# A change to a kernel

A Trainium2 kernel in raw Bass. Each change is traced through the code before it is run; then its result is given, and at the end why.

## The inputs

From the reference program:

~~~python
D_MODEL = 1024
BATCH = 1
SEQ = 1024
DEPTH = 1
DEC_BATCH = 8
DEC_SEQ = 1
PAST_LEN = 8192
PAGE_SIZE = 128
N_MEM = 256
D_MIX = D_MODEL
D_CONV = D_MIX // 2
D_GLA = D_MIX - D_CONV
CONV_W = 31
GLA_HEADS = 4
GLA_DK = D_GLA // 2 // GLA_HEADS
GLA_DV = D_GLA // GLA_HEADS
GLA_RANK = 16
GLA_TAU = 16.0
GLA_CHUNK = 16
XA_HEADS = 4
XA_HD = D_MODEL // XA_HEADS
D_FF = 4 * D_MODEL
EPS = 1e-6
D_IN = 2 * D_CONV + 2 * GLA_HEADS * GLA_DK + GLA_HEADS * GLA_DV + D_GLA + GLA_RANK
kernel_name = 'hybrid_conformer_gla_xattn_decoder_step'
_drawn_inputs = setup_inputs
def setup_inputs(seed: int = 0) -> dict:
    key = jax.random.key(seed)
    ks = jax.random.split(key, 32)
    f32 = jnp.float32
    def nrm(k, shape, scale):
        return scale * jax.random.normal(k, shape, f32)
    return {
        'x_prompt': nrm(ks[0], (BATCH, SEQ, D_MODEL), 1.0),
        'x_sample': nrm(ks[1], (DEC_BATCH, DEC_SEQ, D_MODEL), 1.0),
        'cache_conv': nrm(ks[2], (DEPTH, DEC_BATCH, CONV_W - 1, D_CONV), 0.5),
        'state_gla': nrm(ks[3], (DEPTH, DEC_BATCH, GLA_HEADS, GLA_DK, GLA_DV), 1.0),
        'cache_mem_k': nrm(ks[4], (DEPTH, DEC_BATCH, N_MEM, XA_HEADS, XA_HD), 1.0),
        'cache_mem_v': nrm(ks[5], (DEPTH, DEC_BATCH, N_MEM, XA_HEADS, XA_HD), 1.0),
        'mem_prompt': nrm(ks[6], (BATCH, N_MEM, D_MODEL), 1.0),
        'norm_mix_g': 1.0 + nrm(ks[7], (DEPTH, D_MODEL), 0.02),
        'w_in': nrm(ks[8], (DEPTH, D_MODEL, D_IN), D_MODEL ** -0.5),
        'w_alpha': nrm(ks[9], (DEPTH, GLA_RANK, GLA_HEADS * GLA_DK), GLA_RANK ** -0.5),
        'b_alpha': nrm(ks[10], (DEPTH, GLA_HEADS * GLA_DK), 0.1),
        'w_dw': nrm(ks[11], (DEPTH, CONV_W, D_CONV), CONV_W ** -0.5),
        'b_dw': nrm(ks[12], (DEPTH, D_CONV), 0.02),
        'conv_ln_g': 1.0 + nrm(ks[13], (DEPTH, D_CONV), 0.02),
        'conv_ln_b': nrm(ks[14], (DEPTH, D_CONV), 0.02),
        'gla_norm_g': 1.0 + nrm(ks[15], (DEPTH, GLA_DV), 0.02),
        'w_out': nrm(ks[16], (DEPTH, D_MIX, D_MODEL), D_MIX ** -0.5),
        'norm_xa_g': 1.0 + nrm(ks[17], (DEPTH, D_MODEL), 0.02),
        'mem_norm_g': 1.0 + nrm(ks[18], (DEPTH, D_MODEL), 0.02),
        'w_xq': nrm(ks[19], (DEPTH, D_MODEL, D_MODEL), D_MODEL ** -0.5),
        'w_xk': nrm(ks[20], (DEPTH, D_MODEL, D_MODEL), D_MODEL ** -0.5),
        'w_xv': nrm(ks[21], (DEPTH, D_MODEL, D_MODEL), D_MODEL ** -0.5),
        'w_xo': nrm(ks[22], (DEPTH, D_MODEL, D_MODEL), D_MODEL ** -0.5),
        'norm_ffn_g': 1.0 + nrm(ks[23], (DEPTH, D_MODEL), 0.02),
        'w_up': nrm(ks[24], (DEPTH, D_MODEL, D_FF), D_MODEL ** -0.5),
        'w_down': nrm(ks[25], (DEPTH, D_FF, D_MODEL), D_FF ** -0.5),
        'final_g': 1.0 + nrm(ks[26], (D_MODEL,), 0.02),
    }
def setup_inputs(seed=0):
    import zlib
    import numpy as np
    out = dict(_drawn_inputs(seed))
    spreads = {}
    factors = {'b_dw': 3.599,
     'conv_ln_g': 5.849,
     'conv_ln_b': 7.665,
     'gla_norm_g': 6.857,
     'norm_xa_g': 8.0,
     'mem_norm_g': 2.897,
     'norm_ffn_g': 3.363,
     'final_g': 2.745}
    for name, (base, spread) in spreads.items():
        noise = np.random.default_rng([zlib.crc32(name.encode()), seed]).standard_normal(out[name].shape)
        drawn = base * np.exp(spread * noise) if base else spread * noise
        out[name] = __import__('jax').numpy.asarray(drawn.astype(out[name].dtype))
    for name, factor in factors.items():
        out[name] = (out[name] * factor).astype(out[name].dtype)
    return out
~~~

## The kernel

This version passes the check below. Parts that the changes do not touch are left out, as marked.

~~~python
from contextlib import ExitStack
import concourse.bass as bass
from concourse import mybir
F32 = mybir.dt.float32
F32R = mybir.dt.float32r
I8 = mybir.dt.int8
ALU = mybir.AluOpType
ACT = mybir.ActivationFunctionType
AX = mybir.AxisListType.X
P = 128
D = 1024
KT = D // P
SEQ = 1024
NS = 8
T = NS + SEQ
NB = 3
CB = T // NB
MEM = 256
EPS = 1e-6
DC = 512
CT = DC // P
CW = 31
H = 4
# ... lines 24 to 27 left out
C = 128
NC_ = SEQ // C
# ... lines 30 to 46 left out
N_UNITS = 2 * (len(LEVELS) + 1)
UNIT_PLACE = [(I_V + u // 2, 1 + u % 2) for u in range(N_UNITS - 2)] + [(I_R + 3, 0), (I_R + 3, 1)]
LAST_BLOCK = NB - 1
END_BLOCKS = [(0, NS + 3 * P), (NS + 3 * P, 3 * P), (NS + 6 * P, 2 * P)]
END_GROUPS = [None, [NS + P * i for i in (3, 4, 5)], [NS + P * i for i in (6, 7)]]
END_ROOT = [None, 0, 3]
SLOTS = {}
for _g in range(4):
    SLOTS.setdefault((PLACE["kv", 9 + 2 * _g] + (1, 1, 2, 1)[_g], LAST_BLOCK), []).append(("mv", _g))
for _j in range(2 * NB):
    SLOTS.setdefault((T_IN + I_C, 1), []).append(("z", _j))
for _m in range(4):
    for _g in range(3):
        SLOTS.setdefault((PLACE["in", I_V + _m + 1], _g), []).append(("v", _m, _g))
for _u, (_i, _b) in enumerate(UNIT_PLACE):
# ... lines 62 to 69 stand in the diff
for _h in range(H):
    UNITS += [("s", _h, _p) for _p in range(4)]
    if _h < 2:
        UNITS.append(("k", _h, 0))
UNITS += [("k", 2, 0), ("k", 3, 0)]
UNIT_AT = {u: n for n, u in enumerate(UNITS)}
EXPS = [0]
for _u in UNITS:
    EXPS.append(EXPS[-1] + (2 if _u[0] == "s" else 1))
TAPS = [(m, w) for m in range(CT) for w in range(CW) if m < CT - 1 or w >= POOL_TAPS]
G_MEM, G_MIX, G_XA, G_FF, G_FIN = 0, 8, 16, 24, 32
P_BDW, P_LNG, P_LNB, P_GLAG, P_BAL = 40, 44, 48, 52, 53
P_WDW = 55
NPAR = P_WDW + CT * CW
def build(nc, a, o):
    names = ExitStack()
    with names:
        base = (nc.sbuf_base + 31) // 32 * 32
        def at(name, offset, shape, dt=F32):
            return nc.alloc_sbuf_tensor_at(name, shape, dt, offset=base + offset)
        def sem(name):
            return names.enter_context(nc.semaphore(name))
# ... lines 92 to 110 left out
        ones = at("ones", o1 + 512, [P, P])
# ... lines 112 to 132 left out
        o_sm = o_r + H * T * 4
# ... lines 134 to 140 left out
        r_t = at("r_t", o_u, [P, H, CW - 1 + SEQ])
# ... lines 142 to 146 left out
        w_more = at("w_more", o_u, [P, 2, KT, P])
        x_in = at("x_in", o_y, [P, KT, T])
        m_op = at("m_op", o_v, [P, KT, 2, MEM], F32R)
        m_raw = at("m_raw", o_r, [P, KT, MEM])
        mvt = at("mvt", o_r + 2 * T * 4, [P, 2, 2, MEM])
        m_out = at("m_out", o_r + 3 * T * 4, [P, 2, 2, MEM])
        msq = at("msq", o_z, [P, KT, MEM])
        tap_terms = at("tap_terms", o_v, [P, 3, SEQ])
        acc_split = at("acc_split", o_tmp, [P, 2, T], F32R)
        ones_high = at("ones_high", o2 - MEM * 4, [P, P], F32R)
        smp_prod = rstd[:, 0:NS * CW]
        v_feat = [conv_in[:, 0, 0:T], conv_in[:, 1, 0:T]]
        ln_sum = rstd[:, :]
        ln_sq = [tmp[:, 0, :], conv_in[:, 3, 0:T], tmp[:, 0, :]]
        sc_t = at("sc_t", o_r, [P, 2, NC_, 2, C])
# ... lines 162 to 168 stand in the diff
        o_strip = walpha_mask
        o_sample = small[:, 160:192]
        sample_norm = small[:, 80:112]
        vb = [acc[:, 0:NS * DV], at("vb1", o_cs, [P, NS * DV])]
        ox = o1 + SPLIT
        k_op = at("k_op", ox, [P, 2, 2, 2, MEM], F32R)
        v_op = at("v_op", ox + 8192, [P, 2, 2, 2, MEM], F32R)
        ex = at("ex", ox + 16384, [P, NC_, MEM])
        ex_smp = at("ex_smp", ox + 24576, [P, H, MEM])
        qzs = at("qzs", ox + 28672, [P, 2, 2, NS, 33])
        assert 28672 + 2 * 2 * NS * 33 * 4 <= KT * T * 4
        cache_a = [at(f"cache_a{i}", (4 + 2 * i) * 2 * T * 4, [P, NS, 2 * MEM]) for i in range(2)]
        cache_b = [at(f"cache_b{i}", o1 + 16384 * i, [P, NS, 2 * MEM]) for i in range(4)]
        key_slot = lambda h: cache_a[h] if h < 2 else cache_b[h - 2]
        value_slot = lambda h: (h + 2) % 4
        o_smp = at("o_smp", o_acc, [P, D])
        pz = at("pz", o_tmp, [P, 2, 2, NS, 33])
        PS = [names.enter_context(nc.psum_tensor(f"ps{i}", [P, NB, 512], F32)) for i in range(2)]
# ... lines 187 to 207 left out
        conv_low = sem("conv_low")
# ... lines 209 to 213 left out
        ones_ready = sem("ones_ready")
# ... lines 215 to 252 left out
        conv_normed = sem("conv_normed")
        conv_silu = sem("conv_silu")
        scores_zeroed = sem("scores_zeroed")
        chunk_kv = sem("chunk_kv")
        decays_ready = sem("decays_ready")
        state_ready = sem("state_ready")
        gla_out = sem("gla_out")
        sample_kq_ready = sem("sample_kq_ready")
        q_strip_zeroed = sem("q_strip_zeroed")
        q_strip_ready = sem("q_strip_ready")
        v_spilled = sem("v_spilled")
        v_broadcast = sem("v_broadcast")
        sample_kv = sem("sample_kv")
        sample_state = sem("sample_state")
        sample_out_read = sem("sample_out_read")
        sample_squared = sem("sample_squared")
# ... lines 269 to 274 stand in the diff
        x_reloaded = [sem("x_reloaded0"), sem("x_reloaded1"), sem("x_reloaded2")]
        x_spilled = sem("x_spilled")
        q_block_done = sem("q_block_done")
        q_evicted = sem("q_evicted")
        q_high = sem("q_high")
        q_low = sem("q_low")
        k_raw_loaded = sem("k_raw_loaded")
        v_raw_loaded = sem("v_raw_loaded")
        k_high_done = sem("k_high_done")
        k_low_done = sem("k_low_done")
        v_high_done = sem("v_high_done")
        v_low_done = sem("v_low_done")
        scores_ready = sem("scores_ready")
        max_ready = sem("max_ready")
        exp_ready = sem("exp_ready")
        probs_ready = sem("probs_ready")
# ... lines 291 to 322 left out
        NR = NC_ // 2
        def round_cols(t3, r, par_):
            return t3[:, :, NS + 2 * C * r:NS + 2 * C * (r + 1)].rearrange("p (a b) n -> p a b n", b=2)[:, :, par_, :]
        def by_head(v):
            return v.rearrange("p (h s) -> p h s", h=H)
# ... lines 328 to 339 left out
        def wait_read(eng, name):
            _, b, n = misc(name)
            eng.wait_ge(misc_free[b], n + 1)
# ... lines 343 to 370 left out
        go_bank = [[PS[1][:, 0, :], PS[1][:, 1, :]], [PS[1][:, 2, :], PS[0][:, 2, :]]]
# ... lines 372 to 376 left out
        def _(sp):
            sp.dma_start(par[:, :], a["par"]).then_inc(params_loaded, 16)
            def load_w(t, slot, wait=True):
# ... lines 380 to 385 left out
                dst = raw(t) if isinstance(t, int) else w_raw[:, slot, :, :]
                sp.dma_start(dst, src).then_inc(w_loaded[t % 4 if early else slot], 16)
# ... lines 388 to 403 left out
            for t in range(4, T_XO + 3):
# ... lines 405 to 426 left out
                if t == T_OUT + 2:
                    sp.wait_ge(v_spilled, 16)
                    wait_full(sp, ("unit", N_UNITS - 1, 1))
                    for pair in range(2):
                        for par_ in range(2):
                            h = 2 * pair + par_
                            sp.dma_start(vb[pair][DK * par_:DK * (par_ + 1), :].rearrange("p (s v) -> p s v", s=NS),
                                         v_spill[:, h * DV:(h + 1) * DV].unsqueeze(0).broadcast_to([DK, NS, DV])
                                         ).then_inc(v_broadcast, 16)
                    wait_full(sp, ("kt", 3))
# ... lines 437 to 439 left out
                    sp.wait_ge(gla_square, 2 * NR)
# ... lines 441 to 443 left out
                    sp.wait_ge(gla_gated, H)
# ... lines 445 to 459 left out
                for h in range(1, H):
# ... lines 461 to 497 left out
        def _(gp):
# ... lines 499 to 505 left out
            link(gp.memset(ones[:, :], 1.0))
            link(gp.affine_select(out=ident[:, :], in_=ident[:, :], compare_op=ALU.not_equal, fill=1.0,
# ... lines 508 to 510 left out
            def masks():
# ... lines 512 to 514 left out
                link(gp.affine_select(out=even, in_=even, compare_op=ALU.is_equal, fill=0.0,
                                      base=0, pattern=[[-2, C // 2], [0, 1]], channel_multiplier=1))
                for l, s in enumerate(LEVELS):
                    even, odd = even_odd(mask[:, l + 1, :], s)
                    link(gp.memset(even, 0))
                    nb = C // (2 * s)
                    link(gp.affine_select(out=odd, in_=odd, compare_op=ALU.is_ge, fill=0.0,
                                          base=0, pattern=[[-2 * s, nb], [0, s]], channel_multiplier=1))
                    link(gp.affine_select(out=odd, in_=odd, compare_op=ALU.is_ge, fill=0.0,
# ... lines 524 to 532 left out
            def tap_adds(w0, w1):
                dst = conv_y[:, CT - 1, NS:T]
                for w in range(w0, w1):
# ... lines 536 to 538 left out
                    gp.tensor_tensor(dst, dst, tap_terms[:, w % 3, :], ALU.add).then_inc(tap_added, 1)
            def decay_tree():
                gp.wait_ge(a_ready, 1)
                for s in LEVELS:
# ... lines 543 to 547 left out
                    if s < C // 2:
                        o_ = 2 * SEQ - 2 * SEQ // s
                        dst = a_products[:, o_:o_ + SEQ // s].rearrange("p (a n) -> p a n", a=2)
                    else:
                        dst = small[:, 0:16].rearrange("p (a c) -> p a c", a=2)
                    link(gp.tensor_tensor(dst, v[:, :, :, 0], v[:, :, :, 1], ALU.mult))
                gp.engine_nop().then_inc(tree_ready, 1)
            def lo(t, slot):
# ... lines 556 to 560 left out
                for k in (0, KT // 2):
                    part = slice(k, k + KT // 2)
                    src = raw(t)[:, part, :] if isinstance(t, int) else w_raw[:, slot, part, :]
                    gp.tensor_tensor(split(t, slot)[:, 1, part, :], src,
                                     split(t, slot)[:, 0, part, :].bitcast(F32), ALU.subtract).then_inc(w_low_done, 1)
# ... lines 566 to 595 left out
            for par_ in range(2):
                rows = slice(DK * par_, DK * (par_ + 1))
                link(gp.tensor_copy(q_strip[rows, :, :, 6 + par_], q_t[rows, :, 0:NS]))
                link(gp.tensor_tensor(qd_strip[rows, :, :, 6 + par_], q_t[rows, :, 0:NS],
# ... lines 600 to 606 left out
            for m in range(CT):
                gp.wait_ge(operand_high, 16 + m + 1)
                gp.tensor_tensor(a_op[:, m, 1, :], conv_y[:, m, :], a_op[:, m, 0, :].bitcast(F32), ALU.subtract).then_inc(conv_low, 1)
            wait_full(gp, ("smp", 0))
# ... lines 611 to 624 left out
        def _(act):
# ... lines 626 to 631 left out
            def w_high(t, slot, count=None):
# ... lines 633 to 644 left out
                act.activation(split(t, slot)[:, 0, :, :], src, ACT.Copy).then_inc(w_high_done, 1)
            def acc_high(need):
                act.wait_ge(squares_summed, need)
                act.activation(acc_split[:, 0, :], acc[:, :], ACT.Copy).then_inc(acc_high_done, 1)
# ... lines 649 to 661 left out
            for k in range(KT):
                if k % 4 == 0:
                    act.wait_ge(m_part[k // 4], 16)
                act.activation(m_op[:, k, 0, :], m_raw[:, k, :], ACT.Copy,
# ... lines 666 to 668 left out
            act.activation(msq[:, :, :], m_raw[:, :, :], ACT.Square).then_inc(square_done, 1)
# ... lines 670 to 674 left out
            def square(src, dst_first, j, n0):
                if j == 0:
                    act.activation(acc[:, :], src, ACT.Square).then_inc(square_done, 1)
                else:
                    if j >= 3:
                        act.wait_ge(squares_summed, n0 + j - 1)
                    act.activation(tmp[:, j % 2, :], src, ACT.Square).then_inc(square_done, 1)
            def square_x(k):
                if k % 2 == 0:
                    act.wait_ge(x_part[k // 2], 16)
                if k == 0:
                    act.activation(pcols(1), cols(x_in[:, 0, :]), ACT.Square).then_inc(square_done, 1)
# ... lines 687 to 693 left out
            def x_high(k):
# ... lines 695 to 697 left out
                act.activation(a_op[:, k, 0, :], x_in[:, k, :], ACT.Copy).then_inc(operand_high, 1)
            def read(name, src, dst, **kw):
                bank, b, _ = misc(name)
                wait_full(act, name)
                act.activation(dst, src(bank), ACT.Copy, **kw).then_inc(misc_free[b], 1)
# ... lines 703 to 739 left out
            def evict(i, b):
# ... lines 741 to 745 left out
                if 0 <= ic < 8 and ic % 2 == 0:
                    m = ic // 2
                    if b == 0:
# ... lines 749 to 751 left out
                        act.activation(conv_smp[:, m, :, CW - 1], bank[:, 0:NS], ACT.Copy).then_inc(sample_value_read, 1)
                        act.activation(conv_in[:, m, CW - 1:CW - 1 + CB - NS], bank[:, NS:CB], ACT.Copy).then_inc(signal, 1)
                    else:
                        c0 = CW - 1 - NS + b * CB
                        act.activation(conv_in[:, m, c0:c0 + CB], bank, ACT.Copy).then_inc(signal, 1)
# ... lines 757 to 761 left out
                elif i == I_A:
                    act.activation(a_lr[:, cols_], bank, ACT.Copy).then_inc(signal, 1)
                elif i < I_Q:
                    if i == I_K and b == 0:
                        act.wait_ge(operand_low, 16)
                    act.activation(k_t[:, i - I_K, cols_], bank, ACT.Copy).then_inc(signal, 1)
                elif i < I_V:
                    act.activation(q_t[:, i - I_Q, cols_], bank, ACT.Copy, scale=DK ** -0.5).then_inc(signal, 1)
                elif i < I_R:
# ... lines 771 to 776 left out
                    act.activation(v_feat[m % 2][:, cols_], bank, ACT.Copy).then_inc(signal, 1)
# ... lines 778 to 793 left out
            def v_read(m, g):
# ... lines 795 to 797 left out
                if g < 2:
                    src = PS[1][:, 2, :].rearrange("p (c n) -> p c n", c=4)
                    dst = v_tok[:, 4 * g:4 * g + 4, m * P:(m + 1) * P]
                else:
                    src = PS[1][0:NS, 2, 0:P]
                    dst = v_smp[:, m * P:(m + 1) * P]
                act.activation(dst, src, ACT.Copy).then_inc(v_read_done, 1)
            def scaled_tap(w):
# ... lines 806 to 815 left out
                act.activation(tap_terms[:, w % 3, :], src, ACT.Copy, scale=t_).then_inc(tap_scaled, 1)
            def q_copy(u):
# ... lines 818 to 826 left out
                for par_ in range(2):
                    rows = slice(DK * par_, DK * (par_ + 1))
                    dst = qz[pair][rows, :].rearrange("p (c a n s) -> p c a n s", c=NC_, a=2, s=s_)[:, :, par_, :, :]
                    src = even_odd(q_t[rows, pair, NS:T], s_)[0 if l == 0 else 1].rearrange("p (c n) s -> p c n s", c=NC_)
                    act.activation(dst, src, ACT.Copy).then_inc(q_copied, 1)
            def block_select(u):
                l, pair, s = unit(u)
                for g in range(2):
                    bank, b, _ = misc(("unit", u, g))
                    wait_full(act, ("unit", u, g))
                    dst = sc_t[:, pair, 4 * g:4 * g + 4, :, :].rearrange("p c a (n e s) -> p (c a) n e s", e=2, s=s)
                    src = bank[:, :].rearrange("p (x n s) -> p x n s", x=8, s=s)
                    for n_ in range(C // (2 * s)):
                        rows = slice(2 * s * n_, 2 * s * n_ + s)
                        ins = act.activation(dst[rows, :, n_, 1, :], src[rows, :, n_, :], ACT.Copy)
                        if n_ == C // (2 * s) - 1:
# ... lines 843 to 849 left out
            def key_read(g):
                read(("kt", g), lambda b: b[:, :].rearrange("p (c a n) -> p c a n", c=2, a=2), k_in[:, 2 * g:2 * g + 2, :, :])
            for i in range(N_IN):
                for b in range(NB):
# ... lines 854 to 871 left out
                    if (i, b) == (I_C + 1, 0):
# ... lines 873 to 875 left out
                        act.activation(small[:, 16:32].rearrange("p (a s) -> p a s", a=2), la[:, :, 0:NS],
                                       ACT.Copy).then_inc(decays_ready, 1)
# ... lines 878 to 890 left out
                    if (i, b) in ((I_R + 2, 1), (I_R + 2, 2)):
                        for m in ((0, 1, 2), (3,))[b - 1]:
                            act.wait_ge(centered, m + 1)
                            if m == 3:
                                act.wait_ge(centered_summed, 2)
                            act.activation(ln_sum if m == 0 else ln_sq[m - 1], conv_y[:, m, :], ACT.Square).then_inc(centered_square, 1)
                    if (i, b) == (I_R + 3, 1):
                        act.activation(small[:, 130:131], small[:, 128:129], ACT.Ln)
                        act.wait_ge(var_ready, 1)
                        link(act.activation(cols(ln_sum), pcols(1), ACT.Ln, bias=small[:, 128:129], scale=1.0 / DC))
                        act.activation(pcols(1), cols(ln_sum), ACT.Exp, scale=-0.5).then_inc(ln_scale_ready, 1)
            def silu(m):
                act.wait_ge(conv_normed, m + 1)
                act.activation(conv_y[:, m, :], conv_y[:, m, :], ACT.Silu, bias=par[:, P_LNB + m:P_LNB + m + 1],
                               scale=par[:, P_LNG + m:P_LNG + m + 1]).then_inc(conv_silu, 1)
            def conv_high(m):
                act.wait_ge(conv_silu, m + 1)
                act.activation(a_op[:, m, 0, :], conv_y[:, m, :], ACT.Copy).then_inc(operand_high, 1)
# ... lines 909 to 916 stand in the diff
                    wait_full(act, ("sum", r, pair))
                    act.activation(sc_t[:, pair, 2 * r:2 * r + 2, :, :], bank[:, :].rearrange("p (b c n) -> p c b n", b=2, n=C),
                                   ACT.Ln, bias=small[:, 128:129], scale=1.0 / DV).then_inc(misc_free[b], 1)
            act.activation(ones_high[:, :], ones[:, :], ACT.Copy).then_inc(ones_ready, 1)
            silu(0)
            silu(1)
            key_read(2)
            key_read(3)
            silu(2)
            silu(3)
            act.wait_ge(tile_done, T_OUT)
            square_round(0)
            for m in range(CT):
                conv_high(m)
            square_round(1)
# ... lines 932 to 947 stand in the diff
                act.activation(rows, rows, ACT.Exp, scale=-0.5).then_inc(gla_rstd, 1)
            act.wait_ge(sample_gated, 2)
            for h in range(H):
                act.wait_ge(gla_gated, h + 1)
                act.activation(a_op[:, CT + h, 0, :], r_t[:, h, 0:T], ACT.Copy).then_inc(operand_high, 1)
            act.wait_ge(gla_states_stored, 32)
            def residual_tile(t, m, gain, n_op, n_sq):
                act.wait_ge(ps_free, t + 1)
                if gain is not None:
                    act.activation(b_op[:, m, 0, :], x_res[:, m, :], ACT.Copy,
                                   scale=par[:, gain + m:gain + m + 1]).then_inc(operand_high, 1)
                square(x_res[:, m, :], None, m, n_sq)
                if t not in (T_OUT, T_XO):
                    w_high(t + 2, (t + 2) % 2)
            w_high(T_OUT + 2, T_OUT % 2)
# ... lines 963 to 966 left out
            def key_high(h):
# ... lines 968 to 972 left out
                act.activation(k_op[:, h % 2, 0, :, :], k_raw[:, :, :], ACT.Copy).then_inc(k_high_done, 1)
            def value_high(h):
# ... lines 975 to 977 left out
                act.activation(v_op[:, h % 2, 0, :, :], v_raw[:, :, :], ACT.Copy).then_inc(v_high_done, 1)
            def q_top(n, b):
# ... lines 980 to 983 left out
                act.activation(a_op[:, n, 0, c_], tmp[:, n % 2, c_], ACT.Copy).then_inc(q_high, 1)
            def exps(n):
# ... lines 986 to 990 left out
                for i in range(2 if kind == "s" else 1):
                    dst = ex[:, 2 * p + i, :] if kind == "s" else ex_smp[:, h, :]
                    act.activation(dst, M[n % 2][:, i * MEM:(i + 1) * MEM], ACT.Exp, bias=small[:, 32 + col + i:33 + col + i],
# ... lines 994 to 997 left out
            def pt_round(h, u):
# ... lines 999 to 1002 left out
                act.activation(pt_cols(h, 0), PS[1][:, 0:2, :], ACT.Copy).then_inc(pt_high, 1)
            def attn_round(h, u):
                for d in range(2):
                    act.wait_ge(attn_out, 4 * h + (d + 1 if u == 0 else 4))
                    act.activation(a_op[:, 2 * h + d, 0, NS + 512 * u:NS + 512 * (u + 1)], PS[1][:, d, :],
                                   ACT.Copy).then_inc(attn_high, 1)
# ... lines 1009 to 1050 left out
            act.wait_ge(sample_attn_turned, H)
            act.activation(a_op[:, :, 0, 0:NS], M[1][:, 64:128].rearrange("p (k s) -> p k s", s=NS),
                           ACT.Copy).then_inc(sample_attn_high, 1)
# ... lines 1054 to 1058 left out
            def up(t, j, m, count):
                act.wait_ge(ps_free, t + 1)
                act.activation(tmp[:, j, :], tmp[:, j, :], ACT.Square).then_inc(scalar_step, 1)
                act.wait_ge(scalar_step, n_up0 + count + 1)
                dst = a_op[:, bass.ds(m, 1), 0, :].rearrange("p a n -> p (a n)")
                act.activation(dst, tmp[:, j, :], ACT.Copy).then_inc(hidden_high, 1)
# ... lines 1065 to 1082 left out
            def final_gain(x, m):
                return act.activation(x, x, ACT.Copy, scale=par[:, G_FIN + m:G_FIN + m + 1])
# ... lines 1085 to 1094 left out
            for b, (c0, w) in enumerate(END_BLOCKS):
                for j, m in enumerate((KT - 2, KT - 1)):
# ... lines 1097 to 1099 left out
                    act.activation(tmp[:, j, c0:c0 + w], x_res[:, m, c0:c0 + w], ACT.Square).then_inc(end_square, 1)
# ... lines 1101 to 1112 left out
        def _(pe):
# ... lines 1114 to 1132 left out
            def sums(need, n_sums, width=None):
                pe.wait_ge(squares_summed, need)
                for j, (c0, w) in enumerate(ALL if width is None else [(0, width)]):
                    if j >= 2:
                        pe.wait_ge(sums_read, n_sums + j - 1)
                    pe.matmul(M[j % 2][:, 0:w], ones[:, :], acc[:, c0:c0 + w], start=True, stop=True).then_inc(sums_ready, 1)
            def split_sums(n, n_sums):
                pe.wait_ge(ones_ready, 1)
                pe.wait_ge(acc_low_done, n)
                for j, (c0, w) in enumerate(ALL):
                    if j >= 2:
                        pe.wait_ge(sums_read, n_sums + j - 1)
                    pe.matmul(M[j % 2][:, 0:w], ones_high[:, :], acc_split[:, 0, c0:c0 + w], start=True, stop=False)
                    pe.matmul(M[j % 2][:, 0:w], ones_high[:, :], acc_split[:, 1, c0:c0 + w], start=False, stop=True).then_inc(sums_ready, 1)
            def fill(name, ops):
                bank, b, n = misc(name)
                if n >= 1:
                    pe.wait_ge(misc_free[b], n)
                ops(bank).then_inc(misc_full[b], 1)
            def mv_turn(g):
                def ops(bank):
                    for j in range(2):
                        for mt in range(2):
                            last = pe.transpose(bank[:, (2 * mt + j) * P:(2 * mt + j + 1) * P],
                                                mvt[:, g % 2, j, mt * P:(mt + 1) * P], ident[:, :])
                    return last
                pe.wait_ge(ps_free, PLACE["kv", 9 + 2 * g] + 1)
                fill(("mv", g), ops)
            def z_product(j):
                pair, b = divmod(j, NB)
                fill(("z", j), lambda bank: pe.matmul(bank[:, 0:CB], walpha[:, pair * P:(pair + 1) * P],
                                                      a_lr[:, b * CB:(b + 1) * CB], start=True, stop=True))
            def v_turn(m, g):
# ... lines 1166 to 1170 left out
                else:
                    for j in range(4):
                        c = 4 * g + j
                        last = pe.transpose(bank[:, j * P:(j + 1) * P], src[:, NS + C * c:NS + C * (c + 1)], ident[:, :])
                last.then_inc(v_turned, 1)
            def channel_sum(signal):
                for b in range(NB):
                    last = pe.matmul(PS[1][:, b, 0:CB], ones[:, :], ln_sum[:, b * CB:(b + 1) * CB], start=True, stop=True)
                last.then_inc(signal, 1)
            def unit_scores(u, g):
                l, pair, s = unit(u)
                def ops(bank):
                    for j in range(4):
                        c = 4 * g + j
                        last = pe.matmul(bank[:, j * C:(j + 1) * C], k_t[:, pair, NS + C * c:NS + C * (c + 1)],
                                         qz[pair][:, C * c:C * (c + 1)], start=True, stop=True)
                    return last
# ... lines 1188 to 1193 left out
                fill(("unit", u, g), ops)
            def key_turn(g):
                def ops(bank):
                    for j in range(4):
                        c, pair = 2 * g + j // 2, j % 2
                        last = pe.transpose(bank[:, j * P:(j + 1) * P], k_t[:, pair, NS + C * c:NS + C * (c + 1)], ident[:, :])
                    return last
                fill(("kt", g), ops)
# ... lines 1202 to 1229 left out
            def x_sums():
                pe.wait_ge(squares_summed, 1 + KT)
                for b in range(NB):
                    pe.matmul(PS[1][:, b, 0:CB], ones[:, :], acc[:, b * CB:(b + 1) * CB], start=True, stop=True).then_inc(sums_ready, 1)
# ... lines 1234 to 1288 left out
            def chunk_sum(c):
                if c % 2 == 0:
                    wait_read(pe, ("kt", c // 2))
                if c >= 2:
                    pe.wait_ge(state_ready, 2 * (c - 1))
                for h in range(H):
# ... lines 1295 to 1298 left out
            def outputs(r):
                if r == 1:
                    pe.wait_ge(ps_free, T_OUT)
                if r >= 2:
                    pe.wait_ge(gla_square, 2 * (r - 1))
                parts = [(j, 2 * r + j % 2, j // 2, par_) for j in range(4) for par_ in range(2)]
                for j, c, pair, par_ in parts:
                    h = 2 * pair + par_
                    last = pe.matmul(go_bank[r % 2][par_][:, j * C:(j + 1) * C], v_tok[:, c, h * DV:(h + 1) * DV],
                                     sc_t[:, pair, c, par_, :], start=(j == 0), stop=False)
                pe.wait_ge(state_ready, 2 * (2 * r + 1))
                for j, c, pair, par_ in parts:
                    if c >= 1:
                        p0 = DK * par_
                        last = pe.matmul(go_bank[r % 2][par_][:, j * C:(j + 1) * C], state[p0:p0 + DK, c - 1, pair, :],
                                         q_t[p0:p0 + DK, pair, NS + C * c:NS + C * (c + 1)], start=False, stop=(j == 3))
# ... lines 1315 to 1324 stand in the diff
                    for pair in range(2):
                        for g in range(2):
                            for j in range(4):
                                s, w0 = 4 * g + j, 6 - 2 * (2 * pair + g)
                                last = pe.matmul(bank[32 * j:32 * j + 32, 0:DV], strip[:, pair, s, w0:w0 + 32],
                                                 values(pair)[:, s * DV:(s + 1) * DV], start=(first and pair == 0 and g == 0),
                                                 stop=(not first and pair == 1 and g == 1))
                return last
            pe.wait_ge(block_read, 2 * N_IN)
            chunk_sum(0)
            chunk_sum(1)
            key_turn(2)
            key_turn(3)
            for g in range(2):
                wait_read(pe, ("unit", N_UNITS - 1, g))
            pe.wait_ge(q_updated, 16)
            pe.wait_ge(conv_normed, CT)
            outputs(0)
# ... lines 1343 to 1363 stand in the diff
                pe.wait_ge(gla_low, k - CT + 1)
            t = T_OUT
# ... lines 1366 to 1371 stand in the diff
            tile_product(t + 1, (t + 1) % 2, a_op, ALL, wait_conv, range(0, CT))
            for t, ks in ((T_OUT, range(CT, CT + 1)), (T_OUT + 1, range(CT, CT + 1)),
                          (T_OUT, range(CT + 1, KT)), (T_OUT + 1, range(CT + 1, KT))):
                tile_product(t, t % 2, a_op, ALL, wait_gla, ks)
            for m in range(2, KT):
                t = T_OUT + m
                tile_product(t, t % 2, a_op, ALL, no_wait)
            sel = ident[:, :].rearrange("p (j r) -> p r j", r=32)[:, 0:2, :]
            def scores(n):
                kind, h, p = UNITS[n]
                bank = M[n % 2]
                if n == 0:
                    pe.wait_ge(sums_read, 7)
                if n >= 2:
                    pe.wait_ge(exp_ready, EXPS[n - 1])
                if kind == "s":
# ... lines 1388 to 1390 left out
                    for i in range(2):
                        c0 = NS + C * (2 * p + i)
                        for k in range(2):
                            for j, (qp, kp) in enumerate(((0, 0), (0, 1), (1, 0))):
                                last = pe.matmul(bank[:, i * MEM:(i + 1) * MEM], a_op[:, 2 * h + k, qp, c0:c0 + C],
# ... lines 1396 to 1413 left out
            def turn(h, u):
# ... lines 1415 to 1421 left out
                for mt in range(2):
                    for j in range(4):
                        last = pe.transpose(PS[1][:, mt, j * C:(j + 1) * C], ex[:, 4 * u + j, mt * P:(mt + 1) * P], ident[:, :])
# ... lines 1425 to 1456 left out
            def sample_back(h):
                pe.wait_ge(sample_attn_read, h + 1)
                pe.wait_ge(sample_probs_placed, H)
# ... lines 1460 to 1598 left out
            def end_sum_wide():
                c0, w = END_BLOCKS[0]
                pe.wait_ge(squares_summed, 25 + KT - 2 + 2)
                pe.matmul(M[0][:, 0:w], ones[:, :], acc[:, c0:c0 + w], start=True, stop=True).then_inc(sums_ready, 1)
# ... lines 1603 to 1617 left out
            for j, c0 in enumerate(END_GROUPS[1]):
                last = pe.matmul(M[1][:, j:j + 1], acc[:, c0:c0 + P], ones[:, 0:1], start=(j == 0), stop=(j == 2))
# ... lines 1620 to 1626 left out
            for j, c0 in enumerate(END_GROUPS[2]):
                pe.matmul(M[0][:, j:j + 1], acc[:, c0:c0 + P], ones[:, 0:1], start=(j == 0), stop=False)
            pe.wait_ge(end_square, 6)
            for j, c0 in enumerate(END_GROUPS[2]):
                last = pe.matmul(M[0][:, j:j + 1], tmp[:, 1, c0:c0 + P], ones[:, 0:1], start=False, stop=(j == 1))
# ... lines 1632 to 1634 left out
        def _(dve):
# ... lines 1636 to 1642 left out
            def low(dst, src, gain, hi, sem_, need):
                dve.wait_ge(sem_, need)
                if gain is None:
                    return dve.tensor_tensor(dst, src, hi.bitcast(F32), ALU.subtract)
                return dve.scalar_tensor_tensor(out=dst, in0=src, scalar=gain, in1=hi.bitcast(F32),
                                                op0=ALU.mult, op1=ALU.subtract)
            def first_low(k0):
                part = slice(k0, k0 + KT // 2)
                dve.tensor_tensor(w_split[:, 0, 1, part, :], w_raw[:, 0, part, :], w_split[:, 0, 0, part, :].bitcast(F32),
                                  ALU.subtract).then_inc(w_low_done, 1)
# ... lines 1653 to 1661 left out
            def kv_evac(g):
# ... lines 1663 to 1665 left out
                if g < 4:
                    dst = m_out[:, g % 2, :, :]
                    if g >= 2:
                        dve.wait_ge(mem_kv_stored[g % 2], 16)
                else:
                    dst = mvt[:, g % 2, :, :]
                    if g >= 6:
                        wait_full(dve, ("mv", g - 6))
                dve.tensor_tensor(dst, kv_pair(g), m_rstd[:, :].unsqueeze(1).broadcast_to([P, 2, MEM]), ALU.mult).then_inc(ps_free, 2)
            def add_square(k):
# ... lines 1676 to 1682 left out
                dst = pcols(1) if k < KT - 1 else cols(acc[:, :])
                dve.tensor_tensor(dst, pcols(1), cols(tmp[:, k % 2, :]), ALU.add).then_inc(squares_summed, 1)
# ... lines 1685 to 1769 left out
            def level_select(u, g):
# ... lines 1771 to 1776 left out
                if u == N_UNITS - 1:
                    dst = sc_t[0:s, pair, 4 * g:4 * g + 4, :, :].rearrange("p c a (e s) -> p (c a) e s", e=2)[:, :, 1, :]
                    src = bank[0:s, :].rearrange("p (x s) -> p x s", x=8)
                    dve.tensor_copy(dst, src).then_inc(misc_free[b], 1)
                    return
                dst = sc_t[:, pair, 4 * g:4 * g + 4, :, :].rearrange("p c a (n e s) -> p (c a) n e s", e=2, s=s_)
                e = 0 if l == 0 else 1
                mk = even_odd(mask[:, l, :], s_)[e].unsqueeze(1).broadcast_to([P, 8, C // (2 * s_), s_])
                dve.copy_predicated(dst[:, :, :, e, :], mk, bank[:, :].rearrange("p (x n s) -> p x n s", x=8, s=s_)).then_inc(misc_free[b], 1)
# ... lines 1786 to 1794 left out
            dve.scalar_tensor_tensor(out=la[:, :, :], in0=la[:, :, :], scalar=0.0, in1=lnz[:, :, :],
                                     op0=ALU.min, op1=ALU.subtract).then_inc(log_a_ready, 1)
# ... lines 1797 to 1833 left out
                        if pair == 0:
                            dve.wait_ge(decays_ready, 1)
                            dve.wait_ge(q_updated, 16)
                        dve.tensor_copy(state[:, 0, pair, :], kvp).then_inc(state_ready, 1)
                    else:
                        if pair == 0:
                            dve.wait_ge(state_ready, 2 * c)
                        dve.scalar_tensor_tensor(out=state[:, c, pair, :], in0=state[:, c - 1, pair, :],
                                                 scalar=small[:, pair * NC_ + c:pair * NC_ + c + 1], in1=kvp,
                                                 op0=ALU.mult, op1=ALU.add).then_inc(state_ready, 1)
            def gate_round(r):
                if r == 0:
                    for h in range(H):
                        wait_in_tile(dve, I_R + h)
                dve.wait_ge(gla_out, r + 1)
                for par_ in range(2):
# ... lines 1850 to 1855 stand in the diff
            state_after(2)
            state_after(3)
# ... lines 1858 to 1869 stand in the diff
            for pair in range(2):
                src = bank[:, 0:P].rearrange("p (j x a g b) -> p a g j x b", j=4, a=2, g=2, b=2, x=4)[:, pair, :, :, 0, :]
                dst = o_sample[:, 16 * pair:16 * pair + 16].rearrange("p (b g j) -> p g j b", b=2, g=2)
# ... lines 1873 to 1878 stand in the diff
            dve.wait_ge(sample_gated, 1)
            dve.wait_ge(sample_rstd, 1)
            dve.tensor_tensor(r4, r4, by_head(sample_norm), ALU.mult).then_inc(sample_gated, 1)
            def gate(h):
                dve.wait_ge(gla_rstd, h + 1)
                dve.wait_ge(gla_products, 2 * NR)
                r3 = r_t[:, h, NS:T].rearrange("p (c n) -> p c n", n=C)
                dve.tensor_tensor(r3, r3, sc_t[:, h // 2, :, h % 2, :], ALU.mult).then_inc(gla_gated, 1)
            def gla_rest(h):
                low(a_op[:, CT + h, 1, :], r_t[:, h, 0:T], None, a_op[:, CT + h, 0, :], operand_high, 21 + h).then_inc(gla_low, 1)
            gate(0)
            gate(1)
            gla_rest(0)
            gate(2)
            gla_rest(1)
# ... lines 1894 to 1896 left out
            def acc_low(n):
                dve.wait_ge(acc_high_done, n)
                dve.tensor_tensor(acc_split[:, 1, :], acc[:, :], acc_split[:, 0, :].bitcast(F32), ALU.subtract).then_inc(acc_low_done, 1)
# ... lines 1900 to 1915 left out
            def key_low(h):
                dve.wait_ge(k_high_done, h + 1)
                dve.tensor_tensor(k_op[:, h % 2, 1, :, :], k_raw[:, :, :], k_op[:, h % 2, 0, :, :].bitcast(F32),
                                  ALU.subtract).then_inc(k_low_done, 1)
            def value_low(h):
                dve.wait_ge(v_high_done, h + 1)
                dve.tensor_tensor(v_op[:, h % 2, 1, :, :], v_raw[:, :, :], v_op[:, h % 2, 0, :, :].bitcast(F32),
                                  ALU.subtract).then_inc(v_low_done, 1)
# ... lines 1924 to 1946 left out
            def pt_rest(h, u):
                dve.wait_ge(pt_high, 2 * h + u + 1)
                dve.tensor_tensor(pt_cols(h, 1), PS[1][:, 0:2, :], pt_cols(h, 0).bitcast(F32), ALU.subtract).then_inc(pt_low, 1)
            def attn_rest(h, u):
                for d in range(2):
                    dve.wait_ge(attn_high, 4 * h + 2 * u + d + 1)
                    c0 = NS + 512 * u
                    dve.tensor_tensor(a_op[:, 2 * h + d, 1, c0:c0 + 512], PS[1][:, d, :],
                                      a_op[:, 2 * h + d, 0, c0:c0 + 512].bitcast(F32), ALU.subtract).then_inc(attn_low, 1)
# ... lines 1956 to 2050 left out
            dve.tensor_tensor(a_op[:, :, 1, 0:NS], M[1][:, 64:128].rearrange("p (k s) -> p k s", s=NS),
                              a_op[:, :, 0, 0:NS].bitcast(F32), ALU.subtract).then_inc(sample_attn_low, 1)
# ... lines 2053 to 2056 left out
            def up(t, j, m, count):
# ... lines 2058 to 2062 left out
                dst = a_op[:, bass.ds(m, 1), 1, :].rearrange("p a n -> p (a n)")
                dve.tensor_tensor(dst, tmp[:, j, :], hi, ALU.subtract).then_inc(hidden_low, 1)
# ... lines 2065 to 2130 left out
def kernel(x_prompt, x_sample, cache_conv, state_gla, cache_mem_k, cache_mem_v, mem_prompt, norm_mix_g, w_in,
# ... lines 2132 to 2183 left out
    return (y[NS:].reshape(1, SEQ, D), y[:NS].reshape(NS, 1, D),
            r["conv_p"].transpose(2, 1, 0).reshape(1, 1, CW - 1, DC),
            r["conv_s"].transpose(2, 3, 1, 0).reshape(1, NS, CW - 1, DC),
            r["gla_p"].reshape(2, DK, 2, DV).transpose(2, 0, 1, 3).reshape(1, 1, H, DK, DV),
            r["gla_s"].reshape(2, DK, 2, NS, DV).transpose(3, 2, 0, 1, 4).reshape(1, NS, H, DK, DV),
            r["mk"].transpose(2, 1, 0).reshape(1, 1, MEM, H, HD),
            r["mv"].transpose(1, 0, 2).reshape(1, 1, MEM, H, HD))
~~~

## The check

Each version is built for the chip and then run in the instruction-level simulator with its race detector on. The run must end, and the outputs must be finite and agree with the reference within bounds. A version can fail by a data race, a semaphore race, a deadlock, NaN or inf, wrong values, a read of memory that it has not written, or a refusal by the build. The simulator fills memory that was never written with NaN and refuses most reads of bytes that still belong to an earlier tile.

## Change 1, to the kernel above

~~~diff
--- before.py
+++ after.py
@@ -62,8 +62,8 @@
     SLOTS.setdefault((PLACE["in", _i], _b), []).extend(("unit", _u, g) for g in range(2))
 MISC = {name: n for n, name in enumerate(
     [name for p in range(T_OUT) for b in range(NB) for name in SLOTS.get((p, b), ()) if name[0] != "v"]
-    + [("kt", g) for g in range(4)] + [("sum", r, pair) for r in range(2) for pair in range(2)] + [("smp", 0)]
-    + [("sum", 2, pair) for pair in range(2)] + [("smp_turn", 0)] + [("sum", 3, pair) for pair in range(2)] + [("smp_sum", 0)])}
+    + [("kt", g) for g in range(4)] + [("smp", 0)] + [("sum", 0, pair) for pair in range(2)] + [("smp_turn", 0)]
+    + [("sum", r, pair) for r in (1, 3, 2) for pair in range(2)] + [("smp_sum", 0)])}
 SLOTS.setdefault((PLACE["in", I_R + 2], 1), []).append(("mean",))
 SLOTS.setdefault((PLACE["in", I_R + 3], 1), []).insert(0, ("var",))
 UNITS = []
@@ -162,7 +162,10 @@
         qz = [acc[:, 0:SEQ], at("qz1", o_cs, [P, SEQ])]
         k_in = at("k_in", o_tmp, [P, NC_, 2, P])
         state = at("state", o_z, [P, NC_, 2, DV])
-        sq_t = at("sq_t", (KT - 2) * 2 * T * 4, [P, H, T])
+        sq_low = at("sq_low", (KT - 2) * 2 * T * 4, [P, 2, H, 2 * C], F32R)
+        sq_high = at("sq_high", (KT - 2) * 2 * T * 4 + 2 * H * 2 * C * 4, [P, 2, H, 2 * C], F32R)
+        sq_raw = at("sq_raw", (KT - 2) * 2 * T * 4, [P, 2, H, 2 * C])
+        sq_last = at("sq_last", (2 * (KT - 3) + 1) * T * 4, [P, H, 2 * C])
         st_smp = at("st_smp", o_k, [P, 2, SEQ])
         q_strip = rstd[:, 0:2 * NS * 38].rearrange("p (a s w) -> p a s w", a=2, s=NS)
         qd_strip = at("qd_strip", CT * 2 * T * 4, [P, 2, NS, 38])
@@ -269,6 +272,8 @@
         sample_rstd = sem("sample_rstd")
         sample_gated = sem("sample_gated")
         gla_square = sem("gla_square")
+        square_high = sem("square_high")
+        square_split = sem("square_split")
         gla_rstd = sem("gla_rstd")
         gla_products = sem("gla_products")
         gla_gated = sem("gla_gated")
@@ -909,8 +914,13 @@
             def square_round(r):
                 for par_ in range(2):
                     act.wait_ge(gla_products, 2 * r + par_ + 1)
-                    act.activation(round_cols(sq_t, r, par_), go_bank[r % 2][par_].rearrange("p (a n) -> p a n", a=2),
-                                   ACT.Square).then_inc(gla_square, 1)
+                    dst = sq_last[:, par_:H:2, :] if r == NR - 1 else sq_raw[:, r % 2, par_:H:2, :]
+                    act.activation(dst, go_bank[r % 2][par_].rearrange("p (a n) -> p a n", a=2), ACT.Square).then_inc(gla_square, 1)
+                if r == NR - 1:
+                    return
+                for par_ in range(2):
+                    act.wait_ge(gla_square, 2 * r + par_ + 1)
+                    act.activation(sq_high[:, r % 2, par_:H:2, :], sq_raw[:, r % 2, par_:H:2, :], ACT.Copy).then_inc(square_high, 1)
             def log_round(r):
                 for pair in range(2):
                     bank, b, _ = misc(("sum", r, pair))
@@ -932,16 +942,17 @@
             log_round(0)
             square_round(2)
             log_round(1)
-            log_round(2)
             square_round(3)
             act.wait_ge(sample_out_read, 1)
             act.activation(sample_norm, o_sample, ACT.Square).then_inc(sample_squared, 1)
             log_round(3)
+            log_round(2)
             bank, b, _ = misc(("smp_sum", 0))
             wait_full(act, ("smp_sum", 0))
             link(act.activation(sample_norm, bank[:, 0:H * NS], ACT.Ln, bias=small[:, 128:129], scale=1.0 / DV))
             act.activation(sample_norm, sample_norm, ACT.Exp, scale=-0.5).then_inc(sample_rstd, 1)
             for pair in range(2):
+                wait_read(act, ("sum", 2, pair))
                 wait_read(act, ("sum", 3, pair))
             for h in range(H):
                 rows = sc_t[:, h // 2, :, h % 2, :]
@@ -1315,10 +1326,18 @@
                 last.then_inc(gla_out, 1)
             def sums_of(r):
                 for pair in range(2):
-                    pe.wait_ge(gla_square, 2 * (r + 1))
-                    fill(("sum", r, pair), lambda bank: pe.matmul(bank[:, :].rearrange("p (b n) -> p b n", b=2), ones[:, :],
-                                                                  sq_t[:, 2 * pair:2 * pair + 2, NS + 2 * C * r:NS + 2 * C * (r + 1)],
-                                                                  start=True, stop=True))
+                    def ops(bank):
+                        dst = bank[:, :].rearrange("p (b n) -> p b n", b=2)
+                        if r == NR - 1:
+                            return pe.matmul(dst, ones[:, :], sq_last[:, 2 * pair:2 * pair + 2, :], start=True, stop=True)
+                        pe.matmul(dst, ones_high[:, :], sq_high[:, r % 2, 2 * pair:2 * pair + 2, :], start=True, stop=False)
+                        return pe.matmul(dst, ones_high[:, :], sq_low[:, r % 2, 2 * pair:2 * pair + 2, :], start=False, stop=True)
+                    if r == NR - 1:
+                        pe.wait_ge(gla_square, 2 * NR)
+                    else:
+                        pe.wait_ge(ones_ready, 1)
+                        pe.wait_ge(square_split, r + 1)
+                    fill(("sum", r, pair), ops)
             def sample_out(bank):
                 for strip, values in ((qd_strip, lambda pair: st_smp[:, pair, :]), (q_strip, lambda pair: vb[pair])):
                     first = strip is qd_strip
@@ -1343,21 +1362,20 @@
             chunk_sum(2)
             chunk_sum(3)
             outputs(1)
-            sums_of(0)
             chunk_sum(4)
             chunk_sum(5)
             outputs(2)
-            sums_of(1)
             chunk_sum(6)
             chunk_sum(7)
             pe.wait_ge(gla_state_loaded, 16)
             pe.wait_ge(sample_kv, 2)
             pe.wait_ge(q_strip_ready, 1)
             fill(("smp", 0), sample_out)
-            sums_of(2)
+            sums_of(0)
             outputs(3)
             wait_read(pe, ("smp", 0))
             fill(("smp_turn", 0), lambda bank: pe.transpose(bank[:, 0:P], o_strip[:, :], ident[:, :]))
+            sums_of(1)
             def wait_conv(k):
                 pe.wait_ge(conv_low, k + 1)
             def wait_gla(k):
@@ -1366,6 +1384,7 @@
             tile_product(t, t % 2, a_op, ALL[:2], wait_conv, range(0, 2))
             sums_of(3)
             tile_product(t, t % 2, a_op, ALL[2:], no_wait, range(0, 2))
+            sums_of(2)
             pe.wait_ge(sample_squared, 1)
             fill(("smp_sum", 0), lambda bank: pe.matmul(bank[:, 0:H * NS], ones[:, :], sample_norm, start=True, stop=True))
             tile_product(t, t % 2, a_op, ALL, wait_conv, range(2, CT))
@@ -1850,6 +1869,10 @@
                     r4 = round_cols(r_t[:, :, 0:T], r, par_)
                     dve.scalar_tensor_tensor(out=r4, in0=go_bank[r % 2][par_].rearrange("p (a n) -> p a n", a=2),
                                              scalar=par[:, P_GLAG:P_GLAG + 1], in1=r4, op0=ALU.mult, op1=ALU.mult).then_inc(gla_products, 1)
+            def square_low(r):
+                dve.wait_ge(square_high, 2 * (r + 1))
+                dve.tensor_tensor(sq_low[:, r % 2, :, :], sq_raw[:, r % 2, :, :], sq_high[:, r % 2, :, :].bitcast(F32),
+                                  ALU.subtract).then_inc(square_split, 1)
             state_after(0)
             state_after(1)
             gate_round(0)
@@ -1858,12 +1881,14 @@
             gate_round(1)
             state_after(4)
             state_after(5)
+            square_low(0)
             gate_round(2)
             state_after(6)
             state_after(7)
             bank, b, _ = misc(("smp", 0))
             wait_full(dve, ("smp", 0))
             dve.tensor_copy(o_strip[:, :], bank[:, 0:DV]).then_inc(misc_free[b], 1)
+            square_low(1)
             gate_round(3)
             bank, b, _ = misc(("smp_turn", 0))
             wait_full(dve, ("smp_turn", 0))
@@ -1873,6 +1898,7 @@
                 link(dve.tensor_copy(dst, src))
             dve.engine_nop().then_inc(misc_free[b], 1)
             dve.engine_nop().then_inc(sample_out_read, 1)
+            square_low(2)
             r4 = r_t[:, :, 0:NS]
             dve.scalar_tensor_tensor(out=r4, in0=by_head(o_sample), scalar=par[:, P_GLAG:P_GLAG + 1], in1=r4,
                                      op0=ALU.mult, op1=ALU.mult).then_inc(sample_gated, 1)
~~~

### Trace

1. The diff, hunk by hunk.
- MISC: new order kt0-3, smp, sum0 p0/p1, smp_turn, sum1, sum3, sum2, smp_sum.
- Buffers: `sq_t` becomes `sq_low`/`sq_raw` (one address), `sq_high` and `sq_last`.
- Semaphores: `square_high` and `square_split` are new.
- ACT `square_round`: writes the new buffers and adds Copy to `sq_high` for rounds 0-2.
- ACT order: log 0, square 2, log 1, square 3, sample square, log 3, log 2; one more `wait_read`.
- PE `sums_of`: two F32R matmuls for rounds 0-2, one F32 for round 3.
- PE order: smp, sums 0, outputs 3, smp_turn, sums 1, part of T_OUT, sums 3, rest, sums 2, smp_sum.
- DVE: `square_low(0..2)` is defined and placed three times.

2. Bytes. T = 1032, so T*4 = 4128. `sq_low` starts at 6*2*4128 = 49536 and takes 2*4*256*4 = 8192. `sq_high` runs from 57728 to 65920. The old `sq_t` ran from 49536 to 66048, so these two stay inside its bytes. `sq_last` starts at 11*4128 = 45408 and takes 4096, ending at 49504, below 49536. No overlap between the three.

3. What else lives at 45408? By the same arithmetic it is the `a_op[:, 5, 1, :]` place, if `a_op` starts at offset 0; the line that allocates it is left out, but `qd_strip` at `CT * 2 * T * 4` and `cache_a` use the same formula. `qd_strip` takes 2*8*38*4 = 2432 bytes from 33024, ending well below. Before, ACT waits `tile_done, T_OUT` ahead of `square_round(0)`, so the input projection has finished reading. After, `gla_rest(1)` writes it on `operand_high` 22, which follows `gla_gated`, `gla_rstd` and ACT's wait for sum 3. The same chain covers places 6 and 7, since `gla_rstd` also follows sum 2. `cache_a[0]` also covers these bytes; its load line is left out, yet tile products of T_OUT read place 5 first.

4. Layout. `go_bank[..][par_]` holds j at column j*C with pair = j//2 and c = 2r + j%2, so `(a n)` gives a = pair and n = 256. The destination `par_:H:2` picks heads par_ and par_+2, which is 2a + par_. The sum takes heads 2*pair and 2*pair+1 as b, 256 columns each, and `log_round` unpacks `(b c n)`. Head and chunk agree, and 512 columns fit one bank.

5. Is the in-place split safe? `square_low` writes `sq_low` over `sq_raw`, equal shape and offsets, element by element. It waits `square_high >= 2(r+1)`; counts go 2, 4, 6. Each Copy on ACT waits `gla_square >= 2r+par_+1`, its own Square, so both the raw and the high reads are ordered. `tensor_tensor` has no 2-port mode per the Trainium skill's VectorE page, so the overlapping-half hazard does not arise. Both inputs start at partition 0.

6. Slot reuse. Round 0 uses slot 0, round 1 slot 1, round 2 slot 0 again, round 3 `sq_last`. `square_round(2)` rewrites slot 0 after `log_round(0)`, whose `wait_full` for pairs 0 and 1 means that the PE has finished both pairs. Each increment sits on the second, low matmul, and the TensorE page has matmuls completing in order, so the high read is finished too. `square_low(2)` follows `square_high` 6. Slot 0 is closed.

7. MISC against the PE order: kt, smp, sum0, smp_turn, sum1, sum3, sum2, smp_sum. They match. The definition of `misc` is left out; taking alternating banks with kt0 in X, bank X holds kt0, kt2, smp, sum0p1, sum1p0, sum3p0, sum2p0, smp_sum, and bank Y holds kt1, kt3, sum0p0, smp_turn, sum1p1, sum3p1, sum2p1. The total stays 15. ACT and DVE both increment `misc_free`, but each fill waits the previous free, so increments in a bank are ordered and no wait can be met by a different one.

8. Deadlock, first part. sum0p1 needs smp freed: DVE copies it after `square_low(0)`, gate 2 and states 6 and 7. `square_low(0)` needs only ACT's round 0; gate 2 needs `outputs(2)`, which needs `gla_square` 2. Both precede. `square_split` 1 is met by then. `ones_ready` comes before `silu(0)` on ACT.

9. Deadlock, second part. smp_turn needs sum0p0 freed by `log_round(0)`; ACT gets there after round 1, which needs gate 1 alone. `outputs(3)` needs `gla_square` 4. sum1p1 needs smp_turn freed; DVE frees it after `square_low(1)` (`square_high` 4, issued before log 0) and gate 3. sums 3 waits `gla_square` 8: ACT's square 3 follows log 1, which needs sums 1, already ahead on the PE. sum2 needs sum3 freed by log 3, which ACT runs before log 2, and `square_split` 3 from `square_low(2)`. `sample_squared` comes before log 3. No cycle.

10. PSUM reuse. T_OUT's third block is PS[0][:, 2], also `go_bank[1][1]`. `ALL[2:]` still follows sums 3, whose wait on `gla_square` 8 covers round 3's ACT square, which itself follows DVE's `gla_products`. The first two blocks come after `wait_read(pe, ("smp", 0))`, which follows DVE's state 7.

11. Could `sc_t` be hit early? `log_round(r)` writes chunks 2r and 2r+1, read by `outputs(r)`; sums r depend on gla_out through the gate. `rows` is read by Exp after `wait_read` of sum 2 and sum 3. Sum 2 is now last in both banks, so the count covers logs 0, 1 and 3 also. The added wait covers the log that the reordering moves.

12. `sp.wait_ge(gla_square, 2 * NR)`: the total is still 8, and it still means that `outputs(3)` and gate 3 are done. What is loaded after it is left out.

13. Operands. `ones_high` (F32R) meets F32R `sq_high` and `sq_low`, written by ACT Copy and a DVE subtract, the pattern of `acc_split`. Round 3 pairs F32 with F32. High plus low keeps the precision of the F32 sum, and ones is exact in either form. `ones_high` is now read earlier than in `split_sums`, but its write is signalled.

14. Weighing. No fault was found. The riskiest new access is round 2's rewrite of slot 0, closed by `log_round(0)` standing before `square_round(2)`; next is `sq_last` over place 5, closed by `gla_rest(1)` behind `operand_high` 22. Hidden lines leave some doubt about other tenants of place 5. The forecast is a pass.

Verdict before the run: it passes the check (chance of passing: 83 in 100).

### Result

The version failed with a data race.

~~~text
PsumBankConflict: PSUM bank conflict (core 0): PE WRITE(ps1) and the earlier Activation READ(ps1) both use PSUM bank 3, partitions 0-31, and nothing orders them: the earlier instruction is Activation instruction #248 and engine PE is only synchronized with Activation instructions through #247.
Prior Instruction I-1251 : ACT Activation wait:S[gla_products]>=5 out=[dt.float32@sq_raw_97_set:[[2048, 128], [512, 2], [1, 256]]] in=[dt.float32@ps1_set:[[1536, 128], [1, 512]], 0, 1, 0] func=ActivationFunctionType.Square  update:S[gla_square]++1
Current Instruction I-4413 :  PE Matmult wait:S[conv_low]>=1 out=[dt.float32@ps1_set:[[1536, 128], [1, 344]]] in=[dt.float32r@a_op_49_set:[[16512, 128], [1, 344]], dt.float32r@w_split_50_set+2048:[[4096, 128], [1, 128]]] start_tensor_calc=True stop_tensor_calc=False tile_size=(128, 128) tile_position=(0, 0) 
~~~

## Trying a fix

PE's first T_OUT product, marked by wait conv_low>=1, writes bank 3, which is PS[1][:, 0, :] and go_bank[0][0]. The earlier ACT read waits gla_products>=5, so it is the first Square of square_round(2). Before the change, sums_of(2) stood ahead of this product and waited gla_square 6. Moving it behind ALL[2:] removed that wait. Now sums_of(1) observes only square_split 2 and, through its bank reuse, log_round(0); ACT issues square_round(2) after that log, matching #248 against #247. DVE's gate_round(2) stays ordered, because square_low(1) follows it. A repair has to make PE see both Squares of round 2, which also guards PS[1][:, 1, :]. A wait directly before ALL[:2] does so and keeps the new order of the sums. ALL[2:] follows gla_square 8 already.

~~~diff
--- before.py
+++ after.py
@@ -1382,4 +1382,5 @@
                 pe.wait_ge(gla_low, k - CT + 1)
             t = T_OUT
+            pe.wait_ge(gla_square, 2 * (NR - 1))
             tile_product(t, t % 2, a_op, ALL[:2], wait_conv, range(0, 2))
             sums_of(3)
~~~

NR is 4, so the wait is for 6, after both ACT reads of go_bank[0] in round 2. They need outputs(2), gate 2 and log_round(0), whose fills all stand earlier on PE, so no cycle forms. The seventh and eighth increments come later on ACT than the six counted. No slot count or byte changes. The remaining risk is a second fault around sq_last or the left-out loads; the printed orderings of both splits and all sums look closed. Chance of passing: 88 in 100.

The patched version passed the check.

The run confirms that the added wait removes the reported conflict and that no further fault shows in the simulator; the patched version was not run on a chip. The patch cures the fault and keeps the whole change. It gives up only the start of T_OUT before round 2's squares end, which their shared banks forbid anyway. One phrase is too narrow: "observes only square_split 2". `sums_of(1)` also has `pe.wait_ge(ones_ready, 1)`, and its fills wait `misc_free`, which DVE raises too.

## Why change 1 failed

The rule is in the message and on the Trainium skill's PSUM page: two engines on one bank and quadrant need ordering. Before the change, the wait inside `sums_of(2)` protected the T_OUT products as well as its own sum. By that page a chip could collide and return wrong data, and a late Square would read product values. Chip timing was not run.

The trace in hindsight. Step 10 went wrong. It says "T_OUT's third block is PS[0][:, 2]" and that the first two blocks follow `wait_read(pe, ("smp", 0))`. That order covers DVE's queue through `state_after(7)` but not ACT's reads of `go_bank[0]` in round 2. The code hinted at the right tile: `outputs(1)`, the first output round to write `PS[0][:, 2, :]`, waits `ps_free` for T_OUT tiles, which suggests that the tile before T_OUT used `PS[0]` and that the next uses `PS[1]`.

The message puts the first block in `ps1`. The body of `tile_product` is left out, but if a tile takes the three banks of one `PS`, the third block is `go_bank[1][0]`; the step's wait of 8 covers that too.

Step 1 noted the new place of sums 2, but no step listed what its wait had protected besides its own sum. Step 14 then ranked only SBUF reuse as the risk. Step 11 also slips in calling sum 2 last in both banks: by the list in step 7, `smp_sum` follows it in bank X, though the added `wait_read` still covers all four logs.

To carry over. When a block with a semaphore wait moves later on an engine's queue, list every access that it used to precede. Find for each the remaining wait that covers the other engines' earlier conflicting accesses, engine by engine: to the same bytes in SBUF, and to the same bank and quadrant in PSUM.
